# Retuned interleaving of the modulation dot products and the operand-sum steps across the context and retention phases

A Trainium2 kernel in Tile, reviewed for correctness before it was run.

## The reference

~~~python
import jax, jax.numpy as jnp
from jax import lax
import numpy as np
D_MODEL = 1024
BATCH = 1
SEQ = 1024
DEPTH = 1
GRID_W = 64
CTX_LEN = 256
RET_HEADS = 8
RET_QK_DIM = 64
RET_V_DIM = 128
RET_QK_WIDTH = RET_HEADS * RET_QK_DIM
RET_V_WIDTH = RET_HEADS * RET_V_DIM
CHUNK = 128
ROPE_BASE = 10000.0
FOURIER_GROUPS = 4
FOURIER_GROUP_DIM = 128
FOURIER_WIDTH = FOURIER_GROUPS * FOURIER_GROUP_DIM
Q_OFF = 0
K_OFF = Q_OFF + RET_QK_WIDTH
V_OFF = K_OFF + RET_QK_WIDTH
G_OFF = V_OFF + RET_V_WIDTH
F_OFF = G_OFF + RET_V_WIDTH
IN_COLS = F_OFF + FOURIER_WIDTH
N_BRANCHES = 2
FFN_DIM = 2816
CONV_W = 3
N_MOD = 6
EPS = 1e-6
kernel_name = "hybrid_retention_fourier_convffn_dit_block"
def rms_norm(x, w):
    x32 = x.astype(jnp.float32)
    y = x32 * lax.rsqrt(jnp.mean(x32 * x32, axis=-1, keepdims=True) + EPS)
    return (y * w.astype(jnp.float32)).astype(x.dtype)
def modulate(h, shift, scale):
    return h * (1 + scale) + shift
def split_heads(t, n_heads):
    b, l, w = t.shape
    return t.reshape(b, l, n_heads, w // n_heads).transpose(0, 2, 1, 3)
def rope_2d(t, row, col):
    n_freq = RET_QK_DIM // 4
    inv = ROPE_BASE ** (-jnp.arange(n_freq, dtype=jnp.float32) / n_freq)
    ang = jnp.concatenate([row[:, None] * inv, col[:, None] * inv], axis=-1)
    cos, sin = jnp.cos(ang), jnp.sin(ang)
    half = RET_QK_DIM // 2
    t1, t2 = t[..., :half], t[..., half:]
    return jnp.concatenate([t1 * cos - t2 * sin, t1 * sin + t2 * cos], axis=-1).astype(t.dtype)
def log_gamma(a):
    return -jnp.exp(a.astype(jnp.float32))
def chunk_retention(q, k, v, a, s0):
    b, h, l, dk = q.shape
    dv = v.shape[-1]
    n = l // CHUNK
    lg = log_gamma(a)
    qc = q.reshape(b, h, n, CHUNK, dk)
    kc = k.reshape(b, h, n, CHUNK, dk)
    vc = v.reshape(b, h, n, CHUNK, dv)
    pos = jnp.arange(CHUNK, dtype=jnp.float32)
    diff = pos[:, None] - pos[None, :]
    intra_decay = jnp.where(diff >= 0, jnp.exp(lg[:, None, None] * jnp.maximum(diff, 0.0)), 0.0)
    scores = jnp.einsum('bhncd,bhnsd->bhncs', qc, kc) * intra_decay[None, :, None]
    intra = jnp.einsum('bhncs,bhnse->bhnce', scores, vc)
    k_dec = kc * jnp.exp(lg[:, None] * (CHUNK - 1 - pos))[None, :, None, :, None]
    kv = jnp.einsum('bhnsd,bhnse->nbhde', k_dec, vc)
    chunk_decay = jnp.exp(lg * CHUNK)[None, :, None, None]
    def step(s, kv_n):
        return chunk_decay * s + kv_n, s
    s_final, s_prev = lax.scan(step, s0.astype(jnp.float32), kv)
    q_dec = qc * jnp.exp(lg[:, None] * (pos + 1))[None, :, None, :, None]
    inter = jnp.einsum('bhncd,nbhde->bhnce', q_dec, s_prev)
    return (intra + inter).reshape(b, h, l, dv), s_final
def retention_state(k, v, a):
    l = k.shape[2]
    lg = log_gamma(a)
    w = jnp.exp(lg[:, None] * (l - 1 - jnp.arange(l, dtype=jnp.float32)))
    return jnp.einsum('bhld,bhle,hl->bhde', k, v, w)
def bidir_retention(q, k, v, a_f, a_b, s_f0, s_b0):
    o_f, s_f = chunk_retention(q, k, v, a_f, s_f0)
    o_b, s_b = chunk_retention(jnp.flip(q, 2), jnp.flip(k, 2), jnp.flip(v, 2), a_b, s_b0)
    return o_f + jnp.flip(o_b, 2), s_f, s_b
def ret_readout(o, g, w_o):
    mu = jnp.mean(o, axis=-1, keepdims=True)
    var = jnp.mean(jnp.square(o - mu), axis=-1, keepdims=True)
    o = (o - mu) * lax.rsqrt(var + EPS)
    b, h, l, dv = o.shape
    o = o.transpose(0, 2, 1, 3).reshape(b, l, h * dv).astype(g.dtype)
    return (o * jax.nn.silu(g)) @ w_o
def fourier_mix(f, w_f):
    b, l, _ = f.shape
    fg = f.reshape(b, l, FOURIER_GROUPS, FOURIER_GROUP_DIM).astype(jnp.float32)
    z = jnp.fft.fft2(fg, axes=(1, 3), norm='ortho').real
    return z.reshape(b, l, FOURIER_WIDTH).astype(f.dtype) @ w_f
def merge_branches(h, ret_d, four_d, w_bg, b_bg, w_out):
    gates = jax.nn.sigmoid(h @ w_bg + b_bg)
    g_r, g_f = jnp.split(gates, N_BRANCHES, axis=-1)
    return (g_r * ret_d + g_f * four_d) @ w_out
def depthwise_conv3(u, w, b):
    up = jnp.pad(u, ((0, 0), (1, 1), (0, 0)))
    return up[:, :-2] * w[0] + up[:, 1:-1] * w[1] + up[:, 2:] * w[2] + b
def conv_ffn(h, w_up, conv_w, conv_b, w_down):
    u = depthwise_conv3(h @ w_up, conv_w, conv_b)
    a, val = jnp.split(u, 2, axis=-1)
    return (jax.nn.gelu(a) * val) @ w_down
def split_proj(p):
    return (p[..., Q_OFF:K_OFF], p[..., K_OFF:V_OFF], p[..., V_OFF:G_OFF],
            p[..., G_OFF:F_OFF], p[..., F_OFF:IN_COLS])
def setup_inputs(seed: int = 0) -> dict:
    key = jax.random.key(seed)
    ks = jax.random.split(key, 24)
    def nrm(k, shape, scale):
        return jax.random.normal(k, shape, jnp.float32) * scale
    d = D_MODEL
    base_decay = jnp.log(-jnp.log1p(-(2.0 ** (-5.0 - jnp.arange(RET_HEADS, dtype=jnp.float32)))))
    return {
        "x": nrm(ks[0], (BATCH, SEQ, d), 1.0),
        "c": nrm(ks[1], (BATCH, d), 1.0),
        "ctx": nrm(ks[2], (BATCH, CTX_LEN, d), 1.0),
        "c_ctx": nrm(ks[3], (d,), 1.0),
        "w_mod": nrm(ks[4], (DEPTH, d, N_MOD * d), 0.5 * d ** -0.5),
        "b_mod": nrm(ks[5], (DEPTH, N_MOD * d), 0.01),
        "norm1_w": 1.0 + nrm(ks[6], (DEPTH, d), 0.05),
        "w_in": nrm(ks[7], (DEPTH, d, IN_COLS), d ** -0.5),
        "ret_decay_f": base_decay[None] + nrm(ks[8], (DEPTH, RET_HEADS), 0.1),
        "ret_decay_b": base_decay[None] + nrm(ks[9], (DEPTH, RET_HEADS), 0.1),
        "w_ret_out": nrm(ks[10], (DEPTH, RET_V_WIDTH, d), RET_V_WIDTH ** -0.5),
        "w_four_out": nrm(ks[11], (DEPTH, FOURIER_WIDTH, d), FOURIER_WIDTH ** -0.5),
        "w_branch_gate": nrm(ks[12], (DEPTH, d, N_BRANCHES * d), d ** -0.5),
        "b_branch_gate": nrm(ks[13], (DEPTH, N_BRANCHES * d), 0.01),
        "w_out": nrm(ks[14], (DEPTH, d, d), d ** -0.5),
        "norm2_w": 1.0 + nrm(ks[15], (DEPTH, d), 0.05),
        "w_up": nrm(ks[16], (DEPTH, d, 2 * FFN_DIM), d ** -0.5),
        "conv_w": nrm(ks[17], (DEPTH, CONV_W, 2 * FFN_DIM), CONV_W ** -0.5),
        "conv_b": nrm(ks[18], (DEPTH, 2 * FFN_DIM), 0.01),
        "w_down": nrm(ks[19], (DEPTH, FFN_DIM, d), FFN_DIM ** -0.5),
        "final_norm_w": 1.0 + nrm(ks[20], (d,), 0.05),
    }
def reference(x, c, ctx, c_ctx, w_mod, b_mod, norm1_w, w_in, ret_decay_f, ret_decay_b,
              w_ret_out, w_four_out, w_branch_gate, b_branch_gate, w_out, norm2_w,
              w_up, conv_w, conv_b, w_down, final_norm_w):
    b, l, _ = x.shape
    rows = l // GRID_W
    row = jnp.repeat(jnp.arange(rows, dtype=jnp.float32), GRID_W)
    col = jnp.tile(jnp.arange(GRID_W, dtype=jnp.float32), rows)
    q_scale = RET_QK_DIM ** -0.5
    silu_c = jax.nn.silu(c)
    silu_cc = jax.nn.silu(c_ctx)
    xc = ctx
    for layer in range(DEPTH):
        last = layer == DEPTH - 1
        wi = w_in[layer]
        a_f, a_b = ret_decay_f[layer], ret_decay_b[layer]
        mod = silu_c @ w_mod[layer] + b_mod[layer]
        sh1, sc1, g1, sh2, sc2, g2 = [m[:, None, :] for m in jnp.split(mod, N_MOD, axis=-1)]
        mc = jnp.split(silu_cc @ w_mod[layer] + b_mod[layer], N_MOD)
        h = modulate(rms_norm(x, norm1_w[layer]), sh1, sc1)
        hc = modulate(rms_norm(xc, norm1_w[layer]), mc[0], mc[1])
        if last:
            kc = split_heads(hc @ wi[:, K_OFF:V_OFF], RET_HEADS)
            vc = split_heads(hc @ wi[:, V_OFF:G_OFF], RET_HEADS)
            s_f = retention_state(kc, vc, a_f)
            s_b = retention_state(jnp.flip(kc, 2), jnp.flip(vc, 2), a_b)
        else:
            qc, kc, vc, gc, fc = split_proj(hc @ wi)
            qc = split_heads(qc, RET_HEADS) * q_scale
            kc = split_heads(kc, RET_HEADS)
            vc = split_heads(vc, RET_HEADS)
            zeros = jnp.zeros((b, RET_HEADS, RET_QK_DIM, RET_V_DIM), jnp.float32)
            oc, s_f, s_b = bidir_retention(qc, kc, vc, a_f, a_b, zeros, zeros)
            yc = merge_branches(hc, ret_readout(oc, gc, w_ret_out[layer]),
                                fourier_mix(fc, w_four_out[layer]),
                                w_branch_gate[layer], b_branch_gate[layer], w_out[layer])
            xc = xc + mc[2] * yc
            hc2 = modulate(rms_norm(xc, norm2_w[layer]), mc[3], mc[4])
            xc = xc + mc[5] * conv_ffn(hc2, w_up[layer], conv_w[layer], conv_b[layer], w_down[layer])
        q, k, v, g, f = split_proj(h @ wi)
        q = rope_2d(split_heads(q, RET_HEADS), row, col) * q_scale
        k = rope_2d(split_heads(k, RET_HEADS), row, col)
        v = split_heads(v, RET_HEADS)
        o, _, _ = bidir_retention(q, k, v, a_f, a_b, s_f, s_b)
        y = merge_branches(h, ret_readout(o, g, w_ret_out[layer]),
                           fourier_mix(f, w_four_out[layer]),
                           w_branch_gate[layer], b_branch_gate[layer], w_out[layer])
        x = x + g1 * y
        h2 = modulate(rms_norm(x, norm2_w[layer]), sh2, sc2)
        x = x + g2 * conv_ffn(h2, w_up[layer], conv_w[layer], conv_b[layer], w_down[layer])
    return rms_norm(x, final_norm_w)
_drawn_inputs = setup_inputs
def setup_inputs(seed=0):
    import zlib
    import numpy as np
    out = dict(_drawn_inputs(seed))
    spreads = {}
    factors = {'b_mod': 4.894, 'norm1_w': 4.289, 'b_branch_gate': 33.104, 'norm2_w': 3.36, 'conv_b': 8.0}
    for name, (base, spread) in spreads.items():
        noise = np.random.default_rng([zlib.crc32(name.encode()), seed]).standard_normal(out[name].shape)
        drawn = base * np.exp(spread * noise) if base else spread * noise
        out[name] = __import__('jax').numpy.asarray(drawn.astype(out[name].dtype))
    for name, factor in factors.items():
        out[name] = (out[name] * factor).astype(out[name].dtype)
    return out
~~~

## The kernel before

This version passed the check below.

Parts that the change does not touch are left out, as marked.

~~~python
from contextlib import ExitStack
import concourse.bass as bass
import concourse.tile as tile
from concourse import mybir
from concourse.masks import make_identity
from concourse._compat import with_exitstack
F32 = mybir.dt.float32
F32R = mybir.dt.float32r
I32 = mybir.dt.int32
AF = mybir.ActivationFunctionType
ALU = mybir.AluOpType
PSUM = bass.MemoryType.PSUM
DRAM = bass.MemoryType.DRAM
P = 128
D = 1024
L = 1024
LC = 256
KD = D // P
NT = L // P
H = 8
QK = 64
FF = 2816
NF = FF // P
NH = NF // 2
EPS = 1e-6
GRID_W = 64
T4 = 17
ONACT = (1,1,0,0)
MODS = {"ctx": 1, "ret": 2, "gr": 2, "f": 1, "g": (1, 1, 1, 1, 1, 2, 3), "re": 1}
SUMS = ((0,), (1, 2), (3,), ())
ONPOOL = (3,5)
SPLIT_U = ((1, 0),)
LOG2E = 1.4426950408889634
MAGIC = 12582912.0
LN2_HI = -0.693359375
LN2_LO = 2.12194440e-4
EXP_C = [1.0, 0.5, 1.0 / 6, 1.0 / 24, 1.0 / 120, 1.0 / 720, 1.0 / 5040]
@with_exitstack
def tile_block(ctx: ExitStack, tc: tile.TileContext, a: dict, out: bass.AP):
    nc = tc.nc
    V, S, T, G = nc.vector, nc.scalar, nc.tensor, nc.gpsimd
    dma = nc.sync.dma_start
    def tt(out, in0, in1, op):
        V.tensor_tensor(out=out, in0=in0, in1=in1, op=op)
    def tsc(out, in0, s1, op0, s2=None, op1=None):
        if op1 is None:
            V.tensor_scalar(out=out, in0=in0, scalar1=s1, scalar2=None, op0=op0)
        else:
            V.tensor_scalar(out=out, in0=in0, scalar1=s1, scalar2=s2, op0=op0, op1=op1)
    def stt(out, in0, s, in1, op0, op1):
        V.scalar_tensor_tensor(out=out, in0=in0, scalar=s, in1=in1, op0=op0, op1=op1)
    ADD, SUB, MUL = ALU.add, ALU.subtract, ALU.mult
    edge = ctx.enter_context(tc.tile_pool(name="edge", bufs=1, side="right"))
    V.memset(edge.tile([P, 120], F32, name="edge"), 0.0)
    const = ctx.enter_context(tc.tile_pool(name="const", bufs=1))
    V.memset(const.tile([P, 40], F32, name="base"), 0.0)
    wps = ctx.enter_context(ExitStack())
    wp = wps.enter_context(tc.tile_pool(name="wp", bufs=2, side="right"))
    ops = ctx.enter_context(ExitStack())
    ap = ops.enter_context(tc.tile_pool(name="ap", bufs=4))
    dr = ctx.enter_context(tc.tile_pool(name="dr", bufs=1, space=DRAM))
    ident = const.tile([P, P], F32, name="ident")
    make_identity(nc, ident)
    silrow = const.tile([P, D], F32, name="silrow")
    modc = const.tile([P, 4, KD], F32, name="modc")
    sel = const.tile([P, 2], F32, name="sel")
    bmodc = const.tile([P, 6, KD], F32, name="bmodc")
    norms = const.tile([P, 2, KD], F32, name="norms")
    a1 = const.tile([P, KD, 2], F32, name="a1")
    b1 = const.tile([P, KD, 2], F32, name="b1")
    a2 = const.tile([P, KD], F32, name="a2")
    b2 = modc[:, 2, :]
    bbg = const.tile([P, 16], F32, name="bbg")
    convw = const.tile([P, 2 * NF, 3], F32, name="convw")
    convb = const.tile([P, 2 * NF], F32, name="convb")
    mhalf = const.tile([P, 4], F32, name="mhalf")
    epsc = const.tile([P, 1], F32, name="epsc")
    ycx = silrow[:, :LC]
    V.memset(mhalf, -0.5)
    V.memset(epsc, EPS)
    r_d = dr.tile([H, P, L], F32, name="r_d")
    sr_d = dr.tile([KD, P, L], F32, name="sr_d")
    sf_d = [dr.tile([P, L], F32, name=f"sf_d{m}") for m in range(KD)]
    f_d = [dr.tile([P, L], F32, name=f"f_d{g}") for g in range(4)]
    s_d = {n: [dr.tile([P, L], F32, name=f"{n}_d{q}") for q in range(2)] for n in ("s1", "s2", "s3", "s4")}
    z_d = [[dr.tile([P, L], F32, name=f"z_d{i}{q}") for q in range(4)] for i in range(2)]
    t_d = dr.tile([KD, P, L], F32, name="t_d")
    g_d = [dr.tile([1, L], F32, name=f"g_d{i}") for i in range(2)]
    def split(hi, lo, src):
        S.copy(hi, src)
        tt(lo, src, hi.bitcast(F32), SUB)
    def wload(w, i, name, scale=None, pool=None):
        hi, lo = ((pool or wp).tile([P, 2048], F32R, tag=f"w{n}", name=f"{name}{i}{n}") for n in ("hi", "lo"))
        for s in range(2):
            raw = wp.tile([P, 1024], F32, tag="wraw", bufs=3, name=f"{name}{i}r{s}")
            dma(raw, w[i, s])
            if scale is not None:
                tt(raw, raw, scale, MUL)
            c = slice(s * 1024, s * 1024 + 1024)
            split(hi[:, c], lo[:, c], raw)
        return hi, lo
    def wload_k(w, i, name, k=KD, scale=None, pool=None):
        return view(wload(w, i, name, scale, pool), "p (k n) -> p k n", k=k)
    def mm3(o, l, r, first, last):
        T.matmul(o, l[0], r[0], start=first, stop=False)
        T.matmul(o, l[0], r[1], start=False, stop=False)
        T.matmul(o, l[1], r[0], start=False, stop=last)
    def view(w, rest, **kw):
        return tuple(t.rearrange(rest, **kw) for t in w)
    def pick(w, *idx):
        return tuple(t[idx] for t in w)
    ALL = slice(None)
    def blk(i, n=P):
        return slice(i * n, i * n + n)
    pst = ctx.enter_context(ExitStack())
    pr = [pst.enter_context(tc.tile_pool(name="pr0", bufs=2, space=PSUM))]
    kps = ctx.enter_context(ExitStack())
    kp = kps.enter_context(tc.tile_pool(name="kp", bufs=1, space=PSUM))
    rcount = [0]
    def mmt(name):
        return pm[0].tile([P, 1024], F32, tag="mm", name=name)
    halves = []
    def half():
        if not halves:
            for i in (0, 1):
                ps = rt(f"half{i}")
                halves.extend((ps[:, :256], ps[:, 256:]))
        halves.append(halves.pop(0))
        return halves[-1]
    pm = []
    def rt(name):
        rcount[0] += 1
        return pr[rcount[0] % len(pr)].tile([P, 512], F32, tag="r", name=name)
    def mod_cols(pool, sil, w, j):
        ps = half()
        for s in range(2):
            raw = pool.tile([P, 1024], F32, tag="mraw", bufs=8, name=f"m1_{j}r{s}")
            dma(raw, w[j, s])
            for q in range(4):
                T.matmul(ps[32 * q:32 * q + 32, :], sil[:, 4 * s + q, :], raw[:, blk(q, 256)],
                         start=(s == 0), stop=(s == 1), tile_position=(0, 32 * q))
        rows = pool.tile([P, 256], F32, tag="mrows", bufs=2, name=f"m1_{j}rows")
        S.copy(rows, ps)
        pc = ps[:, 0:4]
        for b in range(2):
            T.matmul(pc[:, 2 * b:2 * b + 2], rows[:, blk(b)], sel, start=True, stop=True)
        tsc(a1[:, j, :], pc[:, 0:2], bmodc[:, 0, j:j + 1], ADD, 1.0, ADD)
        tsc(a1[:, j, :], a1[:, j, :], norms[:, 0, j:j + 1], MUL)
        tsc(b1[:, j, :], pc[:, 2:4], bmodc[:, 1, j:j + 1], ADD)
    def mod_dot(i):
        raw = wp.tile([P, 1024], F32, tag="wraw", bufs=3, name=f"mt{i}")
        dma(raw, a["wmT"][i])
        q, j = divmod(i, KD)
        acc = const.tile([P, 2], F32, tag="modh", bufs=2, name=f"mh{i}")
        for h in range(2):
            c = blk(h, 512)
            V.scalar_tensor_tensor(out=raw[:, c], in0=raw[:, c], scalar=1.0, in1=silrow[:, c], op0=MUL, op1=MUL,
                                   accum_out=acc[:, h:h + 1])
        stt(modc[:, q, j:j + 1], acc[:, 0:1], acc[:, 1:2], bmodc[:, 2 + q, j:j + 1], ADD, ADD)
        if j == KD - 1:
            if q == 1:
                stt(a2, modc[:, 1, :], 1.0, norms[:, 1, :], ADD, MUL)
            elif q != 2:
                ps = rt(f"gt{q}")
                T.transpose(out=ps[0:KD, 0:P], in_=modc[:, q, :], identity=ident)
                row = const.tile([KD, P], F32, tag="grow", name=f"gr{q}")
                S.copy(row, ps[0:KD, 0:P])
                dma(g_d[q // 3].rearrange("a (k p) -> (a k) p", p=P), row)
    def t2(pool, name, n=512, dt=F32, tag="t2"):
        return pool.tile([P, 512], dt, tag=tag, bufs=T2[tag], name=name)[:, :n]
    def expo(dst, x, pool, n, shift, lim):
        t1, tr, ti = (t2(pool, f"e{c}", n, dt, "t2b") for c, dt in (("k", F32), ("r", F32), ("i", I32)))
        tsc(x, x, -lim, ALU.max, 88.0, ALU.min)
        tsc(t1, x, LOG2E, MUL, MAGIC, ADD)
        tsc(t1, t1, -MAGIC, ADD)
        stt(tr, t1, LN2_HI, x, MUL, ADD)
        stt(tr, t1, LN2_LO, tr, MUL, ADD)
        tsc(ti, t1, 127.0 + shift, ADD)
        V.tensor_single_scalar(ti, ti, 23, op=ALU.logical_shift_left)
        tsc(t1, tr, EXP_C[6], MUL)
        for c in EXP_C[5::-1]:
            stt(t1, t1, c, tr, ADD, MUL)
        stt(dst, t1, 1.0, ti.bitcast(F32), ADD, MUL)
    def rstd_bc(pool, ones, slices, n, name, y=None):
        ps = half()
        for k in range(KD):
            sq = t2(pool, f"sq{name}{k}", n)
            q = 32 * (k % 4)
            S.activation(sq, slices[k], AF.Square)
            T.matmul(ps[q:q + 32, :n], ones[:, 0:32], sq, start=(k < 4), stop=(k >= 4), tile_position=(0, q))
        part = t2(pool, f"pt{name}", n)
        S.copy(part, ps[:, :n])
        T.matmul(ps[:, :n], ones[:, 128:256], part, start=True, stop=True)
        if y is None:
            y = pool.tile([P, n], F32, name=f"y{name}")
        u, v = (t2(pool, f"{c}{name}", n) for c in "uv")
        S.activation(y, ps[:, :n], AF.Abs_reciprocal_sqrt, bias=epsc, scale=1.0 / D)
        tsc(v, ps[:, :n], 1.0 / D, MUL, EPS, ADD)
        tt(u, y, y, MUL)
        tt(u, u, v, MUL)
        tsc(u, u, -0.5, MUL, 1.5, ADD)
        tt(y, y, u, MUL)
        return y
    def h_slice(src, y, hi, lo, k, col, on_act):
        m, b = a1[:, k, col:col + 1], b1[:, k, col:col + 1]
        if on_act:
            tt(src, src, y, MUL)
            S.activation(src, src, AF.Identity, bias=b, scale=m)
            split(hi, lo, src)
        else:
            stt(src, src, m, y, MUL, MUL)
            S.activation(hi, src, AF.Identity, bias=b)
            stt(lo, src, b, hi.bitcast(F32), ADD, SUB)
    hT = [tuple(ap.tile([P, KD, 512], F32R, tag="A", name=f"h{t}{n}") for n in "hl") for t in range(2)]
    T2 = {"t2": 5}
    with tc.tile_pool(name="sp", bufs=1) as sp:
        xh = [sp.tile([P, KD, 512], F32, name=f"xh{t}") for t in range(2)]
        ccs = sp.tile([P, KD, 2], F32, name="ccs")
        sil = sp.tile([P, KD, 32], F32, name="sil")
        ones = sp.tile([P, 256], F32, name="ones")
        V.memset(sil, 0.0)
        dma(ccs, a["cc"])
        S.activation(sil[:, :, 0:2], ccs, AF.Silu)
        V.memset(ones[:, 0:128], 1.0)
        V.memset(ones[:, 128:256], 1.0 / 32)
        w0 = [None] * KD
        groups = [(g // 2, blk(g % 2, 256), (2 * g, 2 * g + 1)) for g in range(4)]
        def load_x(g):
            t, c, _ = groups[g]
            for q in range(2):
# ... lines 231 to 234 left out
        w0t = [tuple(wp.tile([P, 4, 512], F32R, tag=f"w{n}", name=f"w0{i}{n}") for n in ("hi", "lo")) for i in range(2)]
        def load_w0(q):
            raw = wp.tile([P, 1024], F32, tag="wraw", bufs=3, name=f"w0r{q}")
# ... lines 238 to 259 left out
        psk = [kp.tile([P, 512], F32, name=f"pk{n}") for n in range(6)]
# ... lines 261 to 285 left out
        for k in range(1, KD):
# ... lines 287 to 295 left out
            if k == 4:
                cs = [sp.tile([P, 4, 256], F32, tag="mraw", bufs=8, name=f"cs{i}") for i in range(2)]
# ... lines 298 to 322 left out
    with tc.tile_pool(name="rp", bufs=1) as rp:
        def t4(name, shape=(4, 256), dt=F32):
            return rp.tile([P, *shape], dt, tag="t4", bufs=T4, name=name)
# ... lines 326 to 328 left out
        s0_all = rp.tile([P, H, P], F32, name="s0_all")
        small = rp.tile([P, 2, 128], F32, name="small")
        dec, lg, expc = small[:, 0, 0:32], small[:, 0, 32:64], small[:, 0, 64:70]
        ropec = rp.tile([P, NT, 2, 32], F32, name="ropec")
        decm = rp.tile([P, 4, P], F32, name="decm")
# ... lines 334 to 338 left out
        def decay_tables(p):
            x = t2(rp, f"dx{p}", tag="t2b")
            tab = rp.tile([P, 4, P], F32, tag="tab", bufs=1, name=f"tab{p}")
# ... lines 342 to 385 left out
        def retention(p, qkr, vt, tab, sg):
# ... lines 387 to 423 left out
            for t in range(2):
# ... lines 425 to 440 left out
                for i in range(2):
                    h = 2 * p + i
                    st = rp.tile([P, 4, 6], F32, tag="st", bufs=2, name=f"st{h}{t}")
                    mv = rp.tile([P, 4, 2], F32, tag="mv", bufs=2, name=f"mv{h}{t}")
                    rs = rp.tile([P, 4], F32, tag="rst", bufs=2, name=f"rst{h}{t}")
                    nm = rp.tile([P, 4], F32, tag="nm", bufs=2, name=f"nm{h}{t}")
# ... lines 447 to 488 left out
        pm.append(pst.enter_context(tc.tile_pool(name="pm", bufs=2, space=PSUM)))
        pr.append(pst.enter_context(tc.tile_pool(name="pr1", bufs=2, space=PSUM)))
# ... lines 491 to 513 left out
        for p in range(4):
            w = wload_k(a["w_v"], p, "wvc")
            ctx_state(p, lambda k: pick(w, ALL, k))
            run_mods(MODS["ctx"])
        def sums_k(k):
            A11, A12, A21, A22 = ([v[:, k + 4 * h].bitcast(F32) for v in hT[t]] for t in range(2) for h in range(2))
            s = {n: rp.tile([P, 512], F32, tag="sq", bufs=3, name=f"{n}_{k}") for n in s_d}
# ... lines 521 to 529 left out
        retention(0, qkr, vt, tab, sg)
        for k in SUMS[0]:
            sums_k(k)
        for p in range(1, 4):
# ... lines 534 to 548 left out
            retention(p, qkr, vt, tab, sg)
            for k in SUMS[p]:
                sums_k(k)
            run_mods(MODS["ret"])
        for t, n in ((bbg, "bbg"), (convw, "convw"), (convb, "convb")):
            dma(t, a[n])
        w = view(wload(a["w_bg"], 0, "wbr"), "p (j k n) -> p j k n", j=2, k=KD)
        for j in range(2):
            m, ps = 4 * j, mmt(f"gr{4 * j}")
            for t in range(2):
                for k in range(KD):
# ... lines 560 to 562 left out
            G.dma_start(sr_d[m], sr)
        run_mods(MODS["gr"])
        for g in range(2):
            f = t4(f"fc{g}", (L,))
            S.copy(f, f_proj(g))
            G.dma_start(f_d[g], f)
            run_mods(MODS["f"])
    def chain(ps, x, y, first):
        for k in range(4):
# ... lines 572 to 574 left out
    with tc.tile_pool(name="gp", bufs=1, reuse_waits="tile") as gp:
        def wide(name, dt=F32):
            return gp.tile([P, L], dt, tag="F", bufs=4, name=name)
        def rows(name, dt=F32):
            return gp.tile([P, L], dt, tag="c", bufs=4, name=name)
        def t5(name):
            return gp.tile([P, 512], F32, tag="T", bufs=4, name=name)
# ... lines 582 to 584 left out
        for n in ("s2", "s1", "s3"):
            h = gp.tile([P, 2, 4, 512], F32R, name=f"g{n}")
            hops[n] = h[:, 0], h[:, 1]
        fourc = gp.tile([P, 1664], F32, name="fourc")
        cdft = gp.tile([P, 256], F32, name="cdft")[:, 0:129]
        x64 = gp.tile([P, 128], F32, name="x64")[:, 0:20].rearrange("p (a b) -> p a b", b=4)
# ... lines 591 to 604 left out
        def wpair(i, n, tag):
            return wp.tile([P, 2, 2, 512], F32R, tag=tag, name=f"gw{n}{i}")
# ... lines 607 to 609 left out
        def g_load(i, s):
            graw[i, s] = wp.tile([P, 1024], F32, tag="wraw", bufs=3, name=f"gw{i}r{s}").rearrange("p (h n) -> p h n", h=2)
# ... lines 612 to 655 left out
        def spectra(g):
            if g % 2 == 0:
                Xs.append(gp.tile([P, 9, P], F32, tag="X", name=f"X{g // 2}"))
            X = Xs[-1]
# ... lines 660 to 677 left out
            C, SN = cdft[:, 0:65], cdft[:, 65:129]
# ... lines 679 to 693 left out
        OC, OS, DC, DS, DD, EC, ES = 0, 512, 1024, 1152, 1280, 1408, 1536
# ... lines 695 to 698 left out
        def transform(pr_):
            X = Xs[pr_]
# ... lines 701 to 750 left out
        for i in range(1, 8):
# ... lines 752 to 756 left out
            steps[i - 1]()
            run_mods(MODS["g"][i - 1])
        z = [ap.tile([P, 4, L], F32R, tag="A", name=f"z{n}") for n in "hl"]
        for k in range(4):
# ... lines 761 to 775 left out
    pr[:] = [ctx.enter_context(tc.tile_pool(name="px", bufs=8, space=PSUM, reuse_waits="tile"))]
    x2_d = [dr.tile([P, L], F32, name=f"x2_d{n}") for n in range(NT)]
    h_d = [dr.tile([P, L], F32, name=f"h_d{n}") for n in range(4)]
    p_d = [[dr.tile([P, 512], F32, name=f"p_d{q}_{j}") for j in range(NH)] for q in range(7)]
    bp = ops.enter_context(tc.tile_pool(name="bp", bufs=3, reuse_waits="tile"))
    def big(pool, name):
        return pool.tile([P, KD, 512], F32R, tag="A" if pool is ap else "B", name=name)
    def pair(pool, name):
        return pool.tile([P, 2, 4, 512], F32R, tag="A" if pool is ap else "B", name=name)
# ... lines 785 to 787 left out
    def load_r(t):
        r = tuple(big(ap, f"r{t}{n}") for n in "hl")
        for q in range(4):
            raw = wp.tile([P, 1024], F32, tag="wraw", bufs=3, name=f"rraw{t}{q}")
# ... lines 792 to 803 left out
    def ssq(name):
        return const.tile([P, 2], F32, tag="ssq", bufs=8, name=f"ssq{name}")
# ... lines 806 to 809 left out
    def wop(i, name, src, t=None):
        t = t or fw.tile([P, 2, 4, P], F32R, tag="op", bufs=8, name=f"w{name}{i}")
        split(t[:, 0], t[:, 1], src)
        wops[i, name] = t
    def up_load(i, s, raw=None):
        raw = raw or fw.tile([P, 2, 4, P], F32, tag="raw", bufs=3, name=f"u{i}r{s}")
# ... lines 816 to 839 left out
    with tc.tile_pool(name="mp", bufs=2, reuse_waits="tile") as mp:
        g1 = mp.tile([P, L], F32, tag="g1", bufs=1, name="g1")
        dma(g1, g_d[0].partition_broadcast(P))
        def xn(name, shape=(2, 512)):
            return mp.tile([P, *shape], F32, tag="xn", bufs=6, name=name)
# ... lines 845 to 890 left out
        for t in range(2):
            y = tuple(big(ap if t == 0 else bp, f"y{t}{n}") for n in "hl")
            for i in range(4):
# ... lines 894 to 898 left out
                for j in range(2):
                    ps = rt(f"re{t}{i}{j}")
                    for k in range(KD):
                        mm3(ps, pick(w, ALL, k, blk(j)), pick(r, ALL, k), k == 0, k == KD - 1)
# ... lines 903 to 905 left out
                    if t == 0:
                        run_mods(MODS["re"])
                    if t == 1 and i < 2:
                        hops_out(0, 2 * i + j)
            acc = [mp.tile([P, L], F32, tag="acc", bufs=4, name=f"acc{4 * t + n}") for n in range(4)]
# ... lines 911 to 950 left out
            raw = wp.tile([P, 1024], F32, tag="wraw", bufs=3, name="uraw")
            dma(raw, a["w_up"][order[0], 0])
            for j, b in enumerate(("b11", "b21")):
                op = mp.tile([P, 2, 4, P], F32R, tag="acc", bufs=4, name=f"first{b}")
# ... lines 955 to 958 left out
            fw = ops.enter_context(tc.tile_pool(name="fw", bufs=1, side="right", reuse_waits="tile"))
# ... lines 960 to 964 left out
        spare = [mp.tile([P, 2, 4, P], F32, tag="acc", bufs=4, name=f"spare{i}") for i in range(3)]
# ... lines 966 to 970 left out
    with tc.tile_pool(name="ff", bufs=1, reuse_waits="tile") as ff:
        def t5(i, n):
            return ff.tile([P, 4, P], F32, tag="T", bufs=4, name=f"{n}_{i}")
        def up_mm(i):
            x, z, y = bank[i, "x"], bank[i, "z"], rt(f"y{i}")
            ca, cv = (ff.tile([P, L], F32, tag="c", bufs=4, name=f"c{n}{i}") for n in "av")
# ... lines 977 to 990 left out
        def conv(i, ca, cv):
            u = []
            for j, c in ((0, ca), (1, cv)):
                ch = i + NF * j
                tl = ff.tile([P, L], F32, tag="t", bufs=4, name=f"t{i}{j}")
# ... lines 996 to 1002 left out
        def sums(j, pa, pb):
# ... lines 1004 to 1007 left out
            if j < NH - 1:
                s1, s2, s3 = (ff.tile([P, 512], F32, tag="s", bufs=2, name=f"s{q}_{j}") for q in range(1, 4))
# ... lines 1010 to 1022 left out
        def down_first(k):
            raw = fw.tile([P, 2, 512], F32, tag="raw", bufs=3, name=f"d0raw{k}")
# ... lines 1025 to 1048 left out
    with tc.tile_pool(name="dp", bufs=1, reuse_waits="tile") as dp:
        def dop(tag, name, src):
            t = early.pop(tag, None) or dp.tile([P, 2, 512], F32R, tag=tag, bufs=4, name=name)
            split(t[:, 0], t[:, 1], src)
            return t[:, 0], t[:, 1]
        def a_op(q, k):
            raw = early.pop("pr", None) or dp.tile([P, 512], F32, tag="pr", bufs=8, name=f"pr{q}{k}")
# ... lines 1056 to 1064 left out
        def alloc(*nk):
            for n, k in nk:
                raws[n, k] = dp.tile([P, 512], F32, name=f"d{n}_{k}")
        def draw(n, k):
            dma(raws[n, k], a["w_down"][n, k])
        early["oa"] = dp.tile([P, 2, 512], F32R, tag="oa", bufs=4, name="oa04")
        c = [[dp.tile([P, 512], F32, name=f"c{q}{n}") for n in N4] for q in range(3)]
        for k in range(0, NH, 2):
            d3 = dp.tile([P, 2, 512], F32, tag="d3", bufs=8, name=f"d3_{k}")
            raws[3, k], raws[3, k + 1] = d3[:, 0], d3[:, 1]
        early["ob"] = dp.tile([P, 2, 512], F32R, tag="ob", bufs=4, name="ob04")
        alloc(*((1, k) for k in range(8)))
        early["pr"] = dp.tile([P, 512], F32, tag="pr", bufs=8, name="pr04")
        alloc(*((0, k) for k in (*range(8, NH), *range(8))), *((2, k) for k in K), (1, 8), (1, 9), (1, 10))
        X = [rt(f"dx{n}") for n in N4]
# ... lines 1080 to 1086 left out
        Y = [rt(f"dy{n}") for n in N4]
# ... lines 1088 to 1101 left out
        g2 = dp.tile([P, L], F32, name="g2")
        fnw = dp.tile([P, L], F32, name="fnw")
# ... lines 1104 to 1110 left out
        def add_x2(n, q, h, square=True):
            if n not in x2s:
                x2 = dp.tile([P, 2, 512], F32, tag="d3", bufs=8, name=f"x2_{n}")
# ... lines 1114 to 1146 left out
        Z = [rt(f"dz{n}") for n in N4]
# ... lines 1148 to 1170 left out
def _layouts(x, c, ctx, c_ctx, w_mod, b_mod, norm1_w, w_in, ret_decay_f, ret_decay_b, w_ret_out, w_four_out,
# ... lines 1172 to 1174 left out
    C = np.ascontiguousarray
# ... lines 1176 to 1183 left out
    o = {}
    xs, cx = x[0], ctx[0]
    o["xT"] = C(xs.T.reshape(2, 4, P, 4, 256).transpose(3, 0, 2, 1, 4).reshape(8, P, 1024))
    o["xn"] = C(xs.reshape(NT, P, D))
# ... lines 1188 to 1257 left out
def kernel(**inputs):
# ... lines 1259 to 1264 left out
    aps = {n: nc.dram_tensor(n, v.shape, mybir.dt.from_np(v.dtype), kind="ExternalInput").ap()
           for n, v in arrays.items()}
    out = nc.dram_tensor("out", (L, D), F32, kind="ExternalOutput").ap()
# ... lines 1268 to 1272 left out
~~~

## The change

The change moves filler work between phases of the block. The context-state loop no longer carries modulation dot products, and each later retention step carries three instead of two. The sums of the normalised activations move one step later: none after the first retention pair, then two slices each after the second and third. The aim is to unload the Vector engine and the weight-load buffers early and fill time in the retention phase, with the arithmetic left as it was.

~~~diff
--- before.py
+++ after.py
@@ -25,10 +25,10 @@
 EPS = 1e-6
 GRID_W = 64
 T4 = 17
 ONACT = (1,1,0,0)
-MODS = {"ctx": 1, "ret": 2, "gr": 2, "f": 1, "g": (1, 1, 1, 1, 1, 2, 3), "re": 1}
-SUMS = ((0,), (1, 2), (3,), ())
+MODS = {"ctx": 0, "ret": 3, "gr": 2, "f": 1, "g": (1, 1, 1, 1, 1, 2, 3), "re": 1}
+SUMS = ((), (0, 1), (2, 3), ())
 ONPOOL = (3,5)
 SPLIT_U = ((1, 0),)
 LOG2E = 1.4426950408889634
 MAGIC = 12582912.0
~~~

## The check

The check is the build for the chip, then a run in the instruction-level simulator with its race detector on. The run must end, and the outputs must be finite and agree with the reference within bounds. The ways it can end:

A. it passes
B. a data race: two accesses to the same memory (SBUF, PSUM or DRAM) that nothing orders, a PSUM bank conflict among them
C. a semaphore race: a wait that different increments can meet, or an increment or clear that is not ordered with a wait and can change what the wait sees
D. deadlock or hang: instructions wait on each other for ever, whether the build finds the cycle, the simulator stops, or the run times out
E. NaN or inf turns up in an output or on the way
F. wrong values: finite, but they differ from the reference by more than the check allows
G. a read of memory that was never written or still holds another tile's data, or an access out of bounds
H. the build refuses the kernel: no space, an operand or instruction that the hardware rules do not allow, or a check of the builder such as low-precision accumulation
I. the chip stops the program with an error

## The review, before the run

The diff touches only two schedule tables, so the risks are coverage (is every unit still run?), order against consumers, and rotation of slots.

**SUMS.** Before, `((0,), (1, 2), (3,), ())` covers k = 0..3 once. After, `((), (0, 1), (2, 3), ())` also covers 0..3 once. `sums_k` reads `hT`, which sits in `ap` under tag "A" with four buffers. All four stay allocated through this phase. Results go to `s_d`, whose reader appears to be the later `gp` section. The "sq" tag has three buffers for four tiles per call, exactly as before. Safe.

**MODS, counted by trips.** `mod_dot(i)` does `q, j = divmod(i, KD)`. With four planes in `modc` and KD = 8, there are 32 units, i = 0..31. The visible call sites give:
- `MODS["ctx"]` in `for p in range(4)`: 4 trips.
- `MODS["ret"]` in `for p in range(1, 4)`: 3 trips, because `retention(0, ...)` stands outside the loop and is followed only by the sums.
- `MODS["gr"]` after the j loop: 1 trip.
- `MODS["f"]`: 2 trips.
- `MODS["g"]`: 1+1+1+1+1+2+3 = 10.
- `MODS["re"]` under `if t == 0`, with 4 values of i and 2 of j: 8 trips.

Before: 4·1 + 3·2 + 2 + 2 + 10 + 8 = 32, which is exact.
After: 4·0 + 3·3 + 2 + 2 + 10 + 8 = 31.

Four units leave the context loop and only three are added in the retention loop. The numbers would balance only if "ret" had four trips. Unless hidden lines drain the remainder, `mod_dot(31)` is never issued.

**What unit 31 does.** It has q = 3, j = 7. It writes the last column of `modc[:, 3, :]`. Because `j == KD - 1`, it also triggers the transpose, the copy to `row`, and `dma(g_d[q // 3]...)`, that is, the only visible write of `g_d[1]`. So the loss is the whole second gate row, not one 128-column block. The `dp` section allocates `g2` as [P, L], evidently to be loaded from `g_d[1]` by a partition broadcast like the visible load of `g1` from `g_d[0]`. That load would read a DRAM tile that nothing wrote. Tile gives a slot at first write, so this may be refused at build as a read of an unwritten tile. Otherwise the simulator supplies NaN and every output element passes through it. A finite wrong answer is unlikely.

**Order of the units that do run.**
- Unit 7 (`g_d[0]`) moves from after retention 2 to after retention 3, still long before `g1` is loaded.
- Unit 15 (`a2`) now falls in the third `g` step, before the second norm can need it.
- Unit 23 (the last column of `b2`) slips from the end of the `g` loop to the first `re` step. The second-norm work appears to come only after that i loop, so it is in time.

**Slots and banks.**
- `mod_dot` takes one "wraw" tile of three and releases it after two Vector operations. No weight load has to finish after it to free that slot.
- "modh" has two buffers and short lives.
- `rt(f"gt{q}")` advances `rcount`, so moving unit 7 flips which pool some retention tiles use.
- `silrow` shares bytes with `ycx`. Reading it later only relaxes that hazard, and Tile tracks it.

**Races, semaphores, numerics.** No manual semaphores appear in the code shown, shapes and dtypes are unchanged, and the dot formula is the same.

Least trusted place: the sum of `MODS` against 32, and with it the sole writer of `g_d[1]`. The one thing that would rescue it is a final drain of remaining units in unseen lines. The exact total of 32 before the change suggests the table alone was relied on.

Chances: A 0.19, B 0.01, C 0.01, D 0.04, E 0.18, F 0.03, G 0.43, H 0.10, I 0.01.

Forecast: G

## The result

The version produced NaN or inf.

~~~text
NonfiniteError: g_d1_125 has 131072 nan elements, 100%
~~~

## The repair

A later version passed the same check. Against the failing version:

~~~diff
--- before.py
+++ after.py
@@ -20,19 +20,19 @@
 H = 8
 QK = 64
 FF = 2816
 NF = FF // P
 NH = NF // 2
 EPS = 1e-6
 GRID_W = 64
 T4 = 17
 ONACT = (1,1,0,0)
-MODS = {"ctx": 0, "ret": 3, "gr": 2, "f": 1, "g": (1, 1, 1, 1, 1, 2, 3), "re": 1}
+MODS = {"ctx": 0, "ret": 3, "gr": 3, "f": 1, "g": (1, 1, 1, 1, 1, 2, 3), "re": 1}
 SUMS = ((), (0, 1), (2, 3), ())
 ONPOOL = (3,5)
 SPLIT_U = ((1, 0),)
 LOG2E = 1.4426950408889634
 MAGIC = 12582912.0
 LN2_HI = -0.693359375
 LN2_LO = 2.12194440e-4
 EXP_C = [1.0, 0.5, 1.0 / 6, 1.0 / 24, 1.0 / 120, 1.0 / 720, 1.0 / 5040]
 @with_exitstack
~~~

## Why

**Fault.** The fault is in the edited line `MODS = {"ctx": 0, "ret": 3, "gr": 2, ...}`. It takes four modulation dot products out of one phase and adds only three to another.

The work consists of 32 units. `mod_dot(i)` splits its index with `q, j = divmod(i, KD)`. KD is 8, and `modc` has four planes, so i runs from 0 to 31. The call sites shown give these totals:

| Site | Trips | Before | Failing | Repaired |
|---|---|---|---|---|
| `run_mods(MODS["ctx"])` | 4 | 4 | 0 | 0 |
| `run_mods(MODS["ret"])` | 3 | 6 | 9 | 9 |
| `run_mods(MODS["gr"])` | 1 | 2 | 2 | 3 |
| `run_mods(MODS["f"])` | 2 | 2 | 2 | 2 |
| `run_mods(MODS["g"][i - 1])` | 7 | 10 | 10 | 10 |
| `run_mods(MODS["re"])` | 8 | 8 | 8 | 8 |
| Total | | 32 | 31 | 32 |

The "ret" call stands in `for p in range(1, 4)`, which has three trips. `retention(0, qkr, vt, tab, sg)` comes before that loop and is followed only by the sums. Raising "ret" by one therefore does not make up for lowering "ctx" by one, because the context loop has four trips.

**From the missing unit to the message.** Taken in increasing order, the units that run are 0 to 30. Unit 31 has q = 3 and j = 7. It would fill the last column of plane 3. It also meets `if j == KD - 1`, and q is neither 1 nor 2, so it would run the transpose, the copy to `row` and the store `dma(g_d[q // 3]...)` with `q // 3 == 1`. That is the only write of `g_d[1]` in the code shown.

The columns computed by units 24 to 30 never leave `modc`, so the whole row is missing and not an eighth of it. The DRAM tile `g_d1` stays unwritten, and the simulator fills such memory with NaN. This fits "100%".

The tile is declared `[1, L]`, which is 1024 elements. The message counts 131072, which is 128 × 1024. That is the size of a broadcast read into a [P, L] tile such as `g2`, in the manner of the visible `g_d[0].partition_broadcast(P)`.

**Repair.** The one changed entry, `"gr": 3`, restores the total to 32. Unit 31 then runs in the last "re" trip and writes `g_d[1]`. This cures the fault, because the missing gate values are now computed and stored; nothing masks the NaN.

The new values do no harm of their own once the total is right. `"ctx": 0`, `"ret": 3` and `SUMS = ((), (0, 1), (2, 3), ())` all stand unchanged in the version that passes.

**Not settled.** The body of `run_mods`, the load of `g2` and the meaning of the suffix `_125` are in no line shown. The increasing order of units is inferred from the message and from the exact total of 32. A drain of the remaining units before `g2` is loaded should also cure the fault; not run.

## On a chip

Yes, it should do harm: by the code shown, the second gate row is neither completed nor stored, so the gate on the feed-forward branch would be whatever bytes that DRAM tile held. The output would then be wrong, finite or not, unless those bytes happened to be the right row. This rests on the code; nothing shown says what unwritten HBM contains on a chip.

## The review in hindsight

The review named the cause and chose another letter. The deciding step was the count by trips, "After: 4·0 + 3·3 + 2 + 2 + 10 + 8 = 31", with the note that the first retention call stands outside the loop. It also saw that unit 31 carries "the only visible write of `g_d[1]`" and that the whole row is lost.

The choice of letter turned on "so this may be refused at build as a read of an unwritten tile". The review offered that as a possibility, drew it from how Tile assigns slots, and let it outweigh the next sentence, "Otherwise the simulator supplies NaN". The second sentence was the one that happened.

Nothing in the code shown points to `g_d1` inheriting bytes that still belong to an earlier tile: it is a separately named DRAM tile in a pool with `bufs=1`. For this float DRAM tile, never written, what the read met was the simulator's NaN fill, and the check asks that values stay finite. Following the data that far would have favoured E.

The clearances of `SUMS`, of the slots and of the new place of unit 7 are borne out by the repaired version, which keeps `SUMS`, `"ctx": 0` and `"ret": 3` and passes. The clearances of units 15 and 23 are not tested by it: taken in increasing order, its extra unit puts both back in the steps where they ran before the change.

## What to carry to other kernels

When a table spreads a fixed number of work units over several loops, multiply each entry by the trips of its own call site and compare the sum with the number of units. Entries moved between loops of different trip counts do not balance one for one: here four trips lost one unit each and three gained one. Then see what the last unit does beyond its own share, since it may carry the final store for the whole group. A DRAM tile whose only writer is dropped can build without complaint and show up in the simulator as NaN where it is read.
